# A change to a kernel

A Trainium2 kernel in raw Bass. Each change is traced through the code before it is run; then its result is given, and at the end why.

## The inputs

From the reference program:

~~~python
D_MODEL = 1024
BATCH = 1
SEQ = 256
DEPTH = 4
N_MIXERS = 3
EXPAND = 2
D_INNER = EXPAND * D_MODEL
CONF_KERNEL = 31
SHORT_KERNEL = 3
FOX_HEADS = 16
FOX_HEAD_DIM = D_INNER // FOX_HEADS
Q_BLOCK = 128
NORM_EPS = 1e-6
N_A = (DEPTH + 2) // 3
N_B = (DEPTH + 1) // 3
N_C = DEPTH // 3
DEPTH_2 = 1
HEAD_DIM = 64
REL_BUCKETS = 32
REL_MAX_DIST = 2048
A_HEADS = 8
A_IDX_HEADS = 4
A_IDX_DIM = 64
A_TOPK_MAX = 256
B_HEADS = 8
B_KV_HEADS = 2
B_GROUP = B_HEADS // B_KV_HEADS
B_CMP_LEN = 32
B_CMP_STRIDE = 16
B_SEL_LEN = 64
B_SEL_TOPK_MAX = 16
B_WINDOW = 512
B_Q_BLOCK = 64
C_GROUPS = ((128, 1), (512, 4), (2048, 16))
C_HEADS_PER_GROUP = 4
C_HEADS = C_HEADS_PER_GROUP * len(C_GROUPS)
C_PAD = 2048
REL_HEADS = A_HEADS + B_HEADS + C_HEADS
D_FF = ((8 * D_MODEL + 3 * 256 - 1) // (3 * 256)) * 256
IN_TOTAL = sum(IN_SIZES)
_gather_rows = jax.vmap(lambda a, i: a[i])
_drawn_inputs = setup_inputs
def setup_inputs(seed=0):
    out = dict(first_inputs(seed))
    for name, value in second_inputs(seed + 1).items():
        if name != "x":
            out[name + "_2"] = value
    return out
def setup_inputs(seed=0):
    import zlib
    import numpy as np
    out = dict(_drawn_inputs(seed))
    spreads = {}
    factors = {'a_conv_b': 3.17,
     'a_ln_b': 5.69,
     'b_q_norm': 3.242,
     'b_k_norm': 3.532,
     'qk_norm_g_2': 2.785}
    for name, (base, spread) in spreads.items():
        noise = np.random.default_rng([zlib.crc32(name.encode()), seed]).standard_normal(out[name].shape)
        drawn = base * np.exp(spread * noise) if base else spread * noise
        out[name] = jnp.asarray(drawn.astype(out[name].dtype))
    for name, factor in factors.items():
        out[name] = (out[name] * factor).astype(out[name].dtype)
    return out
~~~

## The kernel

This version passes the check below. Parts that the changes do not touch are left out, as marked.

~~~python
from contextlib import ExitStack
import numpy as np
import concourse.bass as bass
from concourse import mybir
F32 = mybir.dt.float32
F32R = mybir.dt.float32r
ALU = mybir.AluOpType
ACT = mybir.ActivationFunctionType
AX = mybir.AxisListType.X
P = 128
S = 256
TB = S // P
D = 1024
KD = D // P
# ... lines 15 to 20 left out
TAPS_POOL = TAPS - TAPS_DVE
# ... lines 22 to 61 left out
    for tb in range(TB):
# ... lines 63 to 78 left out
def program(nc, t, out):
    ctx = ExitStack()
    with ctx:
        place = [(nc.sbuf_base + 31) // 32 * 32]
        def sb(name, cols, rows=P, dt=F32):
# ... lines 84 to 88 left out
        def sem(name):
            return ctx.enter_context(nc.semaphore(name))
        cst = sb("cst", C_END)
        ident = cst[:, C_ID:C_ID + P]
        ones = cst[:, C_ONE:C_ONE + P]
        blk64 = cst[:, C_B64:C_B64 + P]
        xT = sb("xT", KD * S)[:, :].rearrange("p (k t) -> p k t", t=S)
        sqb = sb("sqb", KD * S)[:, :].rearrange("p (k t) -> p k t", t=S)
# ... lines 97 to 99 left out
        std = sb("std", 2 * S)
        rr = sb("rr", 2 * S)
# ... lines 102 to 119 left out
        m_hl = over("m_hl", at_vb, 2 * KD)
        std_r = over("std_r", at_std, 2).rearrange("p k t -> p (k t)")
        def mixt(i):
            if i < 8:
                return sqb[:, i:i + 2, :]
# ... lines 125 to 131 left out
        small = sb("small", 256)
        s_r = over("s_r", place[0], 18).rearrange("p k t -> p (k t)")
        scratch = sb("scratch", 4608)
        qk_flat = qk[:, :, :, :].rearrange("p g a t -> p (g a t)")
        rows = qk_flat[:, 0:11 * P].rearrange("p (r c) -> p r c", c=P)
# ... lines 137 to 142 stand in the diff
        accp = scratch[:, 1924:1924 + 4 * S].rearrange("p (r a w) -> p r a w", a=2, w=S)
        sg = scratch[:, 2948:2948 + 2 * S].rearrange("p (r w) -> p r w", w=S)
        sq4 = scratch[:, 3460:3460 + 4 * S].rearrange("p (r w) -> p r w", w=S)
        Lb = scratch[:, 0:6 * 384].rearrange("p (r w) -> p r w", w=384)
        PT = scratch[:, 2304:2304 + 6 * 384].rearrange("p (r w) -> p r w", w=384)
        bank = [ctx.enter_context(nc.psum_tensor(f"bank{i}", [P, 512], F32)) for i in range(8)]
# ... lines 149 to 153 left out
        def norm_g(i, k):
            return cols[:, 8 * i + k:8 * i + k + 1]
# ... lines 156 to 158 left out
        eps = small[:, 0:1]
        gq = small[:, 1:6]
        fb = small[0:FH, 8:9]
        gate_s = small[:, 16:16 + TB * 24].rearrange("p (b n) -> p b n", b=TB)
        mstat = small[:, 64:64 + 18].rearrange("p (r n) -> p r n", r=3)
        nstat = small[:, 84:84 + 18].rearrange("p (r n) -> p r n", r=3)
        sstat = small[:, 104:104 + 18].rearrange("p (r n) -> p r n", r=3)
# ... lines 166 to 171 stand in the diff
        unit_loaded = [sem(f"unit_loaded{i}") for i in range(RING)]
        half_done = sem("half_done")
        hi_done = sem("hi_done")
        lo_dve = sem("lo_dve")
        lo_pool = sem("lo_pool")
        y_raw = sem("y_raw")
        y_hid = sem("y_hid")
        y_split = sem("y_split")
# ... lines 180 to 185 stand in the diff
        set_dve = sem("set_dve")
        tab_done = sem("tab_done")
        tab_copied = sem("tab_copied")
# ... lines 189 to 191 left out
        x_done = sem("x_done")
        sq_done = sem("sq_done")
        ss_done = sem("ss_done")
        std_done = sem("std_done")
        rr_done = sem("rr_done")
# ... lines 197 to 201 left out
        def wait(eng, s, value):
            if value > 0:
                eng.wait_ge(s, value)
# ... lines 205 to 241 left out
        def cut(u, by_columns, dve, plain=False, rows_of=None, cols_of=P):
# ... lines 243 to 271 left out
        def landed(eng, u):
            before = sum(len(units[v][1]) for v in range(u % RING, u + 1, RING))
            eng.wait_ge(unit_loaded[u % RING], 16 * before)
# ... lines 275 to 283 left out
        def hi_to(act, h_last):
            while hi_at[0] <= min(h_last, len(halves) - 1):
# ... lines 286 to 294 left out
                nc.scalar.copy(piece(whi, h)[:, :, 0:n], src).then_inc(hi_done, 1)
        def lo_to(eng, engine, at, mine, done, h_last):
            while at[0] <= min(h_last, len(halves) - 1):
                h = at[0]
                u, src, k, n, dve = halves[h]
                if is_split(h) and dve == mine:
                    eng.wait_ge(hi_done, n_hi[h])
# ... lines 302 to 316 left out
        NPH = 6
# ... lines 318 to 424 left out
        GAIN = [0, 2, 3, 1, 4, 5]
        rms_bank = [bank[7 if ph in (0, 2) else 3 if ph == 1 else 2] for ph in range(NPH)]
        def rms_square(act, ph, g):
            act.wait_ge(x_done, 4 * ph + g + 1)
            nc.scalar.activation(sqb[:, 2 * g:2 * g + 2, :], xT[:, 2 * g:2 * g + 2, :], ACT.Square).then_inc(sq_done, 1)
        sq_folded = sem("sq_folded")
        def rms_fold(dve, ph, i):
            dve.wait_ge(sq_done, 4 * ph + i + 2)
            wait(dve, sq_folded, 2 * ph - 1 if i else 0)
            nc.vector.tensor_tensor(sqb[:, 0:2, :], sqb[:, 0:2, :], sqb[:, 2 * i + 2:2 * i + 4, :], ALU.add).then_inc(sq_folded, 1)
# ... lines 435 to 438 left out
        def raw_high(act, ph, g):
            act.wait_ge(x_done, 4 * ph + g + 1)
            for k in (2 * g, 2 * g + 1):
                nc.scalar.activation(xh[:, k, :], xT[:, k, :], ACT.Identity, scale=norm_g(GAIN[ph], k)).then_inc(rh_done, 1)
        def raw_low(dve, ph, g):
            for k in (2 * g, 2 * g + 1):
                dve.wait_ge(rh_done, KD * RAW.index(ph) + k + 1)
                nc.vector.scalar_tensor_tensor(xl[:, k, :], xT[:, k, :], norm_g(GAIN[ph], k), xh[:, k, :].bitcast(F32),
                                               ALU.mult, ALU.subtract).then_inc(rl_done, 1)
# ... lines 448 to 465 stand in the diff
                nc.scalar.activation(gq[:, i:i + 1], cols[:, src:src + 1], ACT.Copy, scale=scale).then_inc(gq_done, 1)
        TABLES = ((0, 16), (16, 4), (20, 4), (24, 4))
        def tables_copy(act, vs):
            for v in vs:
                act.wait_ge(tab_done, v + 1)
                nc.scalar.copy(tabs[0:TABLES[v][1], v, :], bank[(2, 7)[v % 2]][0:TABLES[v][1], 0:TABLE]).then_inc(tab_copied, 1)
        def early_rows(pe):
            pe.wait_ge(early_rows_loaded, 16 * 7)
            nc.tensor.transpose(bank[5][:, 0:96], rows[0:96, 1, :], ident[0:96, 0:96]).then_inc(set_done, 1)
            for i in range(4):
                mm = nc.tensor.transpose(bank[6][:, 124 * i:124 * i + 124], rows[0:124, 3 + i, :], ident[0:124, 0:124])
            mm.then_inc(set_done, 1)
        def late_rows(pe):
            pe.wait_ge(late_rows_loaded, 16 * 14)
            pe.wait_ge(rows_copied, 3)
            nc.tensor.transpose(bank[6][:, 0:88], rows[0:88, 0, :], ident[0:88, 0:88])
            nc.tensor.transpose(bank[6][:, 184:232], rows[0:48, 2, :], ident[0:48, 0:48]).then_inc(set_done, 1)
            for i in range(4):
                mm = nc.tensor.transpose(bank[3][:, 124 * i:124 * i + 124], rows[0:124, 7 + i, :], ident[0:124, 0:124])
            mm.then_inc(set_done, 1)
        def tables(pe, vs):
# ... lines 487 to 490 left out
                pe.wait_ge(rest_loaded, 32)
                pe.wait_ge(tab_copied, 2)
            for v in vs:
# ... lines 494 to 517 stand in the diff
            act.wait_ge(ss_done, ph + 1)
            nc.scalar.activation(std[:, 0:S], rms_bank[ph][:, 0:S], ACT.Sqrt, scale=1.0 / D, bias=eps).then_inc(std_done, 1)
        def norm_high(act, ph, g, u):
            act.wait_ge(xr_done, KD * ph + 2 * g + 2)
            if ph == 1:
                act.wait_ge(half_done, u + 2 * g + 2)
            elif g < 3:
                act.wait_ge(raw_used, RAW_USED[ph] + g + 1)
            else:
                group_done(act, u)
            nc.scalar.copy(xh[:, 2 * g:2 * g + 2, :], sqb[:, 2 * g:2 * g + 2, :]).then_inc(xh_done, 1)
        def norm_low(dve, ph, g):
            dve.wait_ge(xh_done, 4 * RESPLIT.index(ph) + g + 1)
# ... lines 531 to 540 stand in the diff
        def rms_dve(dve, ph):
            dve.wait_ge(std_done, ph + 1)
            nc.vector.reciprocal(rr[:, 0:S], std[:, 0:S]).then_inc(rr_done, 1)
            dve.wait_ge(rr_done, ph + 1)
        def norm_dve_all(dve, ph, ks=range(KD)):
            for k in ks:
                nc.vector.scalar_tensor_tensor(sqb[:, k, :], xT[:, k, :], norm_g(GAIN[ph], k), rr[:, 0:S],
                                               ALU.mult, ALU.mult).then_inc(xr_done, 1)
        def raw_scale(dve, ph, i, g, u, to):
            group_done(dve, u)
            nc.vector.tensor_tensor(to.rearrange("p (a t) -> p a t", t=S), bank[g % 2][:, :].rearrange("p (a t) -> p a t", t=S),
                                    rr_both(), ALU.mult).then_inc(raw_ev, 1)
        def raw_wait(eng, ph, i):
            eng.wait_ge(raw_ev, RAW_EV[ph] + i + 1)
        def proj_raw(pe, g, u, ph, opens=False, ends=False):
            b = f_bank if g is None else take_bank(pe, g)
            for a, h in enumerate(hs(u)):
# ... lines 558 to 560 left out
                for k in range(KD):
                    if opens and a == 0:
                        pe.wait_ge(rl_done, KD * RAW.index(ph) + k + 1)
                    nc.tensor.matmul(o, wh[:, k, :], xh[:, k, :], start=(k == 0), stop=False)
                    nc.tensor.matmul(o, wh[:, k, :], xl[:, k, :], start=False, stop=False)
                    mm = nc.tensor.matmul(o, wl[:, k, :], xh[:, k, :], start=False, stop=(k == KD - 1))
                    if ends and h == last(u) and k in (1, 3, 5):
                        mm.then_inc(raw_used, 1)
                    if opens and a == 0 and k == KD - 3:
                        rms_pe(pe, ph)
                mm.then_inc(half_done, 1)
        def products(out, pairs):
            n = len(pairs)
            for i, ((lh, ll), (rh, rl)) in enumerate(pairs):
                nc.tensor.matmul(out, lh, rh, start=(i == 0), stop=False)
# ... lines 576 to 582 stand in the diff
                if is_split(h):
                    split_ready(pe, h)
                    wh, wl = piece(whi, h), piece(wlo, h)
                else:
                    landed(pe, u)
                for k in range(KD):
                    if first and a == 0 and is_split(h):
                        pe.wait_ge(xn_done, 4 * RESPLIT.index(ph) + k // 2 + 1)
                    elif first and a == 0:
                        pe.wait_ge(xr_done, KD * ph + k + 1)
                    if not is_split(h):
                        mm = nc.tensor.matmul(o, halves[h][1][:, k, :], sqb[:, k, :], start=(k == 0), stop=(k == KD - 1))
                        continue
                    nc.tensor.matmul(o, wh[:, k, :], xh[:, k, :], start=(k == 0), stop=False)
# ... lines 597 to 602 stand in the diff
            w = units[u][0]
            for tb in range(TB):
                for k in range(KD):
                    mm = nc.tensor.matmul(b[:, tb * S:tb * S + w], sqb[:, k, tb * P:(tb + 1) * P], raw(u, KD)[:, k, :],
                                          start=(k == 0), stop=(k == KD - 1))
# ... lines 608 to 613 left out
        def out_unit(pe, n, i, hi, lo, nk, ready, base):
            kb, g, u = n["out"][i]
            b = out_bank(n, g)
            if i == 0 and n.get("by_k"):
                for k in range(KD):
# ... lines 619 to 629 left out
            for a, h in enumerate(hs(u)):
# ... lines 631 to 633 left out
                for k in range(KD):
# ... lines 635 to 637 left out
                    first, end = kk == 0 and a == 0, kk == nk - 1
# ... lines 639 to 662 left out
        def group_done(eng, u):
            eng.wait_ge(half_done, last(u) + 1)
# ... lines 665 to 676 left out
        def out_dve(dve, n):
            end = n["out"][-1][0]
            for kb, g, u in n["out"]:
                if kb < end or g < 3:
                    dve_ahead(dve, u)
                if kb == end:
# ... lines 683 to 687 left out
                    nc.vector.tensor_tensor(xT[:, 2 * g:2 * g + 2, :], out_bank(n, g)[:, :].rearrange("p (a t) -> p a t", t=S),
                                            xT[:, 2 * g:2 * g + 2, :], ALU.add).then_inc(x_done, 1)
# ... lines 690 to 696 left out
        def out_dve_ffn(dve, n):
            for i, (g, us) in enumerate(n["out"]):
                dve_ahead(dve, us[-1])
                group_done(dve, us[-1])
                nc.vector.tensor_tensor(xT[:, 2 * i:2 * i + 2, :], bank[g % 2][:, :].rearrange("p (a t) -> p a t", t=S),
                                        xT[:, 2 * i:2 * i + 2, :], ALU.add).then_inc(x_done, 1)
        yr = sb("yr", 3 * S)[:, :].rearrange("p (r t) -> p r t", t=S)
        def y_slot(eng, m):
            wait(eng, y_split, m - 2)
            return yr[:, m % 3, :]
        def y_high(act, m, dst):
            act.wait_ge(y_raw, m + 1)
            nc.scalar.copy(dst, yr[:, m % 3, :]).then_inc(y_hid, 1)
# ... lines 710 to 721 left out
            group_done(act, u)
            nc.scalar.activation(zb[:, 2 * i:2 * i + 2, :], z_bank(n, i)[:, :].rearrange("p (a t) -> p a t", t=S),
                                 ACT.Silu).then_inc(sz_done, 1)
# ... lines 725 to 731 stand in the diff
                if c % 4 == 0 and c:
                    conf_z(act, n, c // 4 - 1)
                g, u = n["vg"][c]
# ... lines 735 to 747 left out
            def square(c):
                act.wait_ge(conv_done, j * KE + c + 1)
                wait(act, sqm_done, j * KE + c - 3)
                nc.scalar.activation(sq4[:, c % 4, :], yb[:, c, :], ACT.Square).then_inc(sqd_done, 1)
            sigmoid(0)
            for c in range(KE):
                act.wait_ge(u_done, j * KE + c + 1)
                for i in range(TAPS_POOL):
# ... lines 756 to 766 left out
                    bias = cols[:, ROWB + j * KE + c:ROWB + j * KE + c + 1] if i == 0 else 0.0
                    nc.scalar.activation(tmp[:, m % 4, :], src, ACT.Identity, scale=taps[:, j, k, c:c + 1],
                                         bias=bias).then_inc(tmp_done, 1)
                if j == 0 and c == 4:
                    write_skew(act)
                if c == 2:
                    act.wait_ge(m0_done, j + 1)
                    nc.scalar.activation(shift, bank[6][:, 0:S], ACT.Copy, scale=-1.0 / P).then_inc(shift_done, 1)
# ... lines 775 to 778 left out
            nc.scalar.activation(std[:, 0:S], std[:, 0:S], ACT.Sqrt, bias=eps).then_inc(lstd_done, 1)
            for c in range(KE + 2):
# ... lines 781 to 793 left out
                nc.scalar.activation(yb[:, c, :], yb[:, c, :], ACT.Silu, scale=lg, bias=lb).then_inc(act_done, 1)
# ... lines 795 to 800 left out
        def conf_pool(pool, n):
            j = n["j"]
            lo_pool_to(pool, last(n["vg"][0][1]))
            for c in range(KE):
                first = (j * KE + c) * TAPS_POOL
                for i in range(2, TAPS_POOL):
# ... lines 807 to 809 left out
                    pool.wait_ge(tmp_done, first + i + 1)
# ... lines 811 to 815 left out
                    if i >= 4:
                        pool.wait_ge(tap_done, first + (1 if i == 4 else 4 if i == 5 else i - 1))
                    a = tmp[:, (first + i - 2) % 4, :] if i < 4 else to
                    nc.gpsimd.tensor_tensor(to, a, tmp[:, (first + i) % 4, :], ALU.add)\
                        .then_inc(tap_done, 3 if i == 3 else 1)
                pool.wait_ge(tap_done, first + TAPS_POOL)
                nc.gpsimd.tensor_tensor(accp[:, c % 2, 0, :], accp[:, c % 2, 0, :], accp[:, c % 2, 1, :], ALU.add).then_inc(pool_sum, 1)
            for c in range(KE):
# ... lines 824 to 829 left out
                nc.gpsimd.tensor_tensor(y_slot(pool, n["y0"] + c), yb[:, c, :], zb[:, c, :], ALU.mult).then_inc(y_raw, 1)
            lo_pool_to(pool, last(n["out"][-1][2]))
        def conf_dve(dve, n):
            j = n["j"]
            for r in range(3):
# ... lines 835 to 841 stand in the diff
                g, u = n["vg"][0]
                raw_scale(dve, n["ph"], 0, g, u, bank[g % 2][:, :])
            def gated(c):
                g, u = n["vg"][c]
# ... lines 846 to 848 left out
                nc.vector.tensor_tensor(up[:, c % 3, TAPS - 1:UPW], bank[g % 2][:, 0:S], sg[:, c % 2, :],
                                        ALU.mult).then_inc(u_done, 1)
            def join(c):
                done = raw_done if c < 3 else conv_done
                dve.wait_ge(pool_sum, j * KE + c + 1)
                chain(dve, nc.vector.tensor_tensor(yb[:, c, :], acc[c % 2][:, 0, :], accp[:, c % 2, 0, :], ALU.add))
                nc.vector.tensor_tensor(yb[:, c, :], acc[c % 2][:, 1, :], yb[:, c, :], ALU.add).then_inc(done, 1)
                dve.wait_ge(done, 3 * j + c + 1 if c < 3 else j * KE + c + 1)
            gated(0)
            dve.wait_ge(rows_copied, 3)
            for c in range(KE + 1):
# ... lines 860 to 882 left out
                if c == 2:
                    dve.wait_ge(shift_done, j + 1)
                    for i in range(2):
                        dve.wait_ge(raw_done, 3 * j + i + 1)
                        nc.vector.tensor_tensor(yb[:, i, :], yb[:, i, :], shift, ALU.add).then_inc(conv_done, 1)
                if c == 3:
                    dve.wait_ge(raw_done, 3 * j + 3)
                    nc.vector.tensor_tensor(yb[:, 2, :], yb[:, 2, :], shift, ALU.add).then_inc(conv_done, 1)
# ... lines 891 to 895 left out
            nc.vector.scalar_tensor_tensor(std[:, 0:S], bank[6][:, 0:S], 1.0 / E, std[:, 0:S], ALU.mult, ALU.subtract).then_inc(var_done, 1)
            chain(dve, nc.vector.tensor_scalar(negm, bank[7][:, 0:S], -1.0 / E, None, ALU.mult))
            def centre(c):
                nc.vector.tensor_tensor(yb[:, c, :], yb[:, c, :], negm, ALU.add).then_inc(dc_done, 1)
# ... lines 900 to 902 left out
            chain(dve, nc.vector.reciprocal(rstd, std[:, 0:S]))
            for c in range(KE + 3):
# ... lines 905 to 910 left out
                if c < KE:
                    dve.wait_ge(dc_done, j * KE + c + 1)
                    nc.vector.tensor_tensor(yb[:, c, :], yb[:, c, :], rstd, ALU.mult).then_inc(dn_done, 1)
                if c >= 3:
                    y_low(dve, n["y0"] + c - 3, y_hi[:, c - 3, :], y_lo[:, c - 3, :])
            out_dve(dve, n)
# ... lines 917 to 924 stand in the diff
                if c == KE - 1:
                    mm.then_inc(mean_done, 1)
            def squares_of(c):
                pe.wait_ge(sqd_done, j * KE + c + 1)
                nc.tensor.matmul(bank[6][:, 0:S], ones, sq4[:, c % 4, :], start=(c == 0), stop=(c == KE - 1)).then_inc(sqm_done, 1)
            for c in range(KE):
# ... lines 931 to 942 stand in the diff
                    nc.tensor.matmul(bank[6][:, 0:S], ones, yb[:, 0, :], start=True, stop=True).then_inc(m0_done, 1)
                if c % 4 == 3:
                    i = c // 4
                    if i:
                        pe.wait_ge(sz_done, j * 8 + i)
                    proj_T(pe, *n["z"][i], at=z_bank(n, i))
# ... lines 949 to 954 left out
            proj_T(pe, *n["z"][4])
# ... lines 956 to 1007 left out
        def scores_dve(dve, A, j):
            job = A.jobs[j]
            r = j % 3
            for i, part in enumerate(job["parts"]):
# ... lines 1012 to 1017 left out
                for tb, (c0, c1) in enumerate(spans(part)):
                    bias = Lb[:, p % 6, c0:c1] if "lay" in part else part["bias"](tb)
# ... lines 1020 to 1022 left out
            dve.wait_ge(A.ttr_done, 2 * A.first[j + 1])
# ... lines 1024 to 1029 left out
            nc.vector.tensor_scalar(d, m, -1.0, 1e29, ALU.mult, ALU.min).then_inc(A.nm_done, 1)
        def exps_act(act, A, j):
# ... lines 1032 to 1034 left out
            for i, part in enumerate(job["parts"]):
                p = A.first[j] + i
                for tb, (c0, c1) in enumerate(spans(part)):
                    nm = nstat[:, r, tb:tb + 1] if job.get("joint") else nstat[:, r, 3 * tb + i:3 * tb + i + 1]
                    nc.scalar.activation(Lb[:, p % 6, c0:c1], Lb[:, p % 6, c0:c1], ACT.Exp, bias=nm, scale=1.0,
                                         accum_out=sstat[:, r, 3 * tb + i:3 * tb + i + 1]).then_inc(A.exp_done, 1)
        def norm_dve(dve, A, j):
# ... lines 1042 to 1044 left out
            dve.wait_ge(A.exp_done, 2 * A.first[j + 1])
# ... lines 1046 to 1073 left out
        def pt_act(act, A, j):
            for i, part in enumerate(A.jobs[j]["parts"]):
# ... lines 1076 to 1079 left out
                nc.scalar.copy(PT[0:rows_, p % 6, 0:w], bank[4 + p % 2][0:rows_, 0:w]).then_inc(A.pt_copied, 1)
# ... lines 1081 to 1123 left out
        def tile_ready(eng, n, G, b):
            if b < 3:
                eng.wait_ge(f_bk, 3 * G + b + 1)
# ... lines 1127 to 1137 left out
        def fox_act(act, n):
# ... lines 1139 to 1141 left out
            def gates_log(act):
                raw_wait(act, n["ph"], 0)
                nc.scalar.activation(fw[:, 0, :], fw[:, 1, :], ACT.Identity, bias=fb).then_inc(f_e, 1)
# ... lines 1145 to 1147 left out
                nc.scalar.activation(fw[:, 1, :], fw[:, 1, :], ACT.Exp, scale=-1.0).then_inc(f_e, 1)
                act.wait_ge(f_e, 3)
                nc.scalar.activation(fw[:, 1, :], fw[:, 1, :], ACT.Ln, bias=1.0).then_inc(f_e, 1)
            def root(stage):
                act.wait_ge(f_ss, 8 * stage + 8)
                nc.scalar.activation(ssr, bank[7][f_rows, :], ACT.Sqrt, scale=1.0 / FD, bias=eps[f_rows, :]).then_inc(f_std, 1)
            def high(stage):
                act.wait_ge(f_rr, stage + 1)
                nc.scalar.copy(rr_hl[stage][f_rows, :], rr[f_rows, :]).then_inc(f_hi, 1)
            for G in range(4):
                for i, u in enumerate(n["qk"][G]):
# ... lines 1159 to 1168 left out
                    if (G, i) == (1, 1):
                        act.wait_ge(f_ct, 1)
                        nc.scalar.copy(c_cols, bank[6][:, 0:TB * FH]).then_inc(f_cols, 1)
# ... lines 1172 to 1180 left out
                for b in range(4):
# ... lines 1182 to 1184 left out
                    nc.scalar.activation(fsq[b].rearrange("p (r t) -> p r t", t=S), qk[:, h:h + 2, G % 2, :], ACT.Square).then_inc(f_sq, 1)
            def evict(j):
# ... lines 1187 to 1190 left out
                for b in range(2):
# ... lines 1192 to 1194 left out
                    else:
                        nc.scalar.copy(vb[:, b, i * 4 * P:(i + 1) * 4 * P], bank[b][:, :]).then_inc(f_ev, 1)
# ... lines 1197 to 1215 left out
        def fox_dve(dve, n):
# ... lines 1217 to 1222 left out
            def scale(s):
# ... lines 1224 to 1721 left out
        def mixers_dve(dve, n):
# ... lines 1723 to 1755 left out
            for m in range(8):
# ... lines 1757 to 1764 left out
                else:
                    nc.vector.scalar_tensor_tensor(at, rel4[:, m % 4, 0:w], vflat[:, tb, V_IW + h:V_IW + h + 1], at,
                                                   ALU.mult, ALU.add).then_inc(i_a, 1)
            dve.wait_ge(i_a, 8)
            for tb in range(TB):
                at = isc[:, 0:P] if tb == 0 else isc[:, P:3 * P]
                mk = cst[:, C_MASK + P:C_MASK + S] if tb == 0 else cst[:, C_MASK:C_MASK + S]
                nc.vector.tensor_tensor(at, at, mk, ALU.add).then_inc(i_a, 1)
# ... lines 1773 to 1789 left out
            for tb in range(TB):
                at = slice(0, P) if tb == 0 else slice(P, 3 * P)
                nc.vector.tensor_scalar(amask[:, at], isc[:, at], -2.0e38, NEG, ALU.is_gt, ALU.mult).then_inc(i_m, 1)
            nc.vector.tensor_copy(ident_r, ident).then_inc(i_m, 1)
            dve.wait_ge(m_std, 1)
            nc.vector.reciprocal(rr[m_rows, :], std[m_rows, :]).then_inc(m_rr, 1)
# ... lines 1796 to 1798 left out
            nc.vector.scalar_tensor_tensor(kcT, kraw, cols[:, QK2 + 3:QK2 + 4], kstd, ALU.mult, ALU.mult).then_inc(k_fin, 1)
            dve.wait_ge(m_hi, 5)
            nc.vector.tensor_tensor(mrr[m_low, :], rr[m_rows, :], mrr[m_rows, :].bitcast(F32), ALU.subtract).then_inc(m_lo, 1)
            gain = {0: cols[:, QK2 + 1:QK2 + 2], AQ: gq[:, 1:2], BQ: gq[:, 2:3], KS: cols[:, QK2 + 3:QK2 + 4],
                    CQ: gq[:, 3:4], CK: cols[:, QK2 + 5:QK2 + 6]}
            def scale(m, q, b):
# ... lines 1805 to 1809 left out
                nc.vector.scalar_tensor_tensor(flat, flat, gcol, b[:, 0:wd], ALU.mult, ALU.mult).then_inc(m_n, 1)
# ... lines 1811 to 1820 left out
            for j in range(NJ + 2):
# ... lines 1822 to 1830 left out
                if j >= 2 and jobs[j - 2]["half"] == 1:
                    tile = jobs[j - 2]["tile"]
                    dve.wait_ge(AM.pv_done, AM.first[j - 1])
# ... lines 1834 to 1836 left out
            for p, (h, _, _, _) in enumerate(n["br"]):
# ... lines 1838 to 1841 left out
                nc.vector.tensor_tensor(gt, gt, br_bank(p)[:, :].rearrange("p (a t) -> p a t", t=S), ALU.mult).then_inc(br_used, 1)
                dve.wait_ge(br_used, p + 1)
                if 4 <= p < 8:
                    nc.vector.tensor_tensor(gt, gt, mixt(2 * (p - 4)), ALU.add).then_inc(br_sum, 1)
                if p >= 8:
                    dve.wait_ge(br_sum, p - 7)
                    nc.vector.tensor_tensor(gt, gt, mixt(2 * (p - 4)), ALU.add).then_inc(mixed, 1)
# ... lines 1849 to 1858 left out
        def mixers_pe(pe, n):
# ... lines 1860 to 1875 left out
            for i, (kind, g, u) in enumerate(n["in"]):
                if i < 4:
                    proj_raw(pe, g, u, n["ph"], i == 0, i == 3)
                elif kind == "nat":
                    if i == 4:
                        pe.wait_ge(xr_done, KD * n["ph"] + KD)
# ... lines 1882 to 1914 left out
                if i == 9:
# ... lines 1916 to 1918 left out
                    for g2 in range(B_G):
                        nc.tensor.transpose(bank[5][0:NCMP, 64 + 64 * g2:128 + 64 * g2], vcT[0:64, g2 * NCMP:(g2 + 1) * NCMP],
                                            ident[0:64, 0:64]).then_inc(k_mm, 1)
# ... lines 1922 to 1982 left out
        def ffn_dve(dve, n):
            rms_dve(dve, n["ph"])
            for i, (g, u) in enumerate(n["gu"]):
# ... lines 1986 to 1996 left out
                nc.vector.tensor_tensor(y_slot(dve, n["y0"] + i), src[:, S:2 * S], sg[:, i % 2, :], ALU.mult).then_inc(y_raw, 1)
# ... lines 1998 to 2008 left out
        row_src = [("a_norm", 0, 0, 16), ("b_norm", 0, 16, 8), ("c_norm", 0, 24, 8), ("norm1_g_2", 0, 32, 8), ("norm2_g_2", 0, 40, 8)]
        block = ctx.enter_context(nc.Block())
        @block.sync
        def _(sp):
            def load(dst, src, done):
                sp.dma_start(dst, src).then_inc(done, 16)
# ... lines 2015 to 2018 left out
            def early_load():
                for i, name in enumerate(("a_conv_b", "a_ln_g", "a_ln_b")):
                    load(rows[32 * i:32 * i + 32, 1, :], t[name].rearrange("a (k p) -> (a k) p", p=P), early_rows_loaded)
                for i in range(4):
                    taps_load(i, early_rows_loaded)
            def late_load():
                for name, r, r0, nr in row_src[1:]:
                    load(rows[r0:r0 + nr, r, :], t[name].rearrange("a (k p) -> (a k) p", p=P), late_rows_loaded)
                load(rows[48:49, 0, :], t["b_q_norm"], late_rows_loaded)
                load(rows[49:50, 0, :], t["b_k_norm"], late_rows_loaded)
                for i in range(2):
                    load(rows[50:56, 0, i * HD:(i + 1) * HD], t["qk_norm_g_2"][0], late_rows_loaded)
                load(rows[56:88, 0, :], t["nsa_cmp_pos_2"][0].rearrange("w (l q) d -> (w l) (q d)", q=2), late_rows_loaded)
                load(rows[0:48, 2, :], t["c_conv_w"][0].rearrange("a (k p) -> (a k) p", p=P), late_rows_loaded)
                for i in range(4, 8):
                    taps_load(i, late_rows_loaded)
                load(hot, t["hot"], table_loaded)
                load(small[0:32, 224:224 + HEADS2], t["rel_bias_2"], table_loaded)
                load(cst[:, 2 * P:C_END], t["cst"][:, 2 * P:C_END], rest_loaded)
                load(fb, t["b_f_bias"].rearrange("a h -> h a"), rest_loaded)
# ... lines 2039 to 2046 stand in the diff
                    if is_split(h):
                        sp.wait_ge(hi_done, n_hi[h])
                        wait(sp, lo_dve, n_dve(h))
# ... lines 2050 to 2059 left out
        def _(pool):
            nc.gpsimd.memset(eps, EPS).then_inc(set_pool, 1)
            pool.wait_ge(set_pool, 1)
            nc.gpsimd.memset(small[32:33, 224:224 + HEADS2], 1.0).then_inc(set_pool, 1)
            pool.wait_ge(set_pool, 2)
            conf_pool(pool, conf0)
            lo_pool_to(pool, last(short["out"][-1][2]))
            conf_pool(pool, conf1)
# ... lines 2068 to 2083 stand in the diff
            conf_pe(pe, conf1)
            mixers_pe(pe, mixers)
            ffn_pe(pe, ffn)
            for i in range(4):
                pe.wait_ge(x_done, 4 * NPH + i + 1)
                for a in range(2):
                    for tb in range(TB):
                        k = 2 * i + a
                        mm = nc.tensor.transpose(bank[2 + i][:, a * S + tb * P:a * S + (tb + 1) * P], xT[:, k, tb * P:(tb + 1) * P], ident)
# ... lines 2093 to 2101 stand in the diff
            conf_dve(dve, conf1)
# ... lines 2103 to 2115 stand in the diff
            short_act(act, short)
            conf_act(act, conf1)
            mixers_act(act, mixers)
            ffn_act(act, ffn)
            ov = out[0].rearrange("(b p) d -> p b d", p=P)
            for i in range(4):
                act.wait_ge(set_dve, 2 * i + 2)
                act.dma_start(ov[:, :, 2 * i * P:(2 * i + 2) * P], xnat[:, :, 2 * i * P:(2 * i + 2) * P]).then_inc(out_stored, 16)
# ... lines 2124 to 2144 left out
~~~

## The check

Each version is built for the chip and then run in the instruction-level simulator with its race detector on. The run must end, and the outputs must be finite and agree with the reference within bounds. A version can fail by a data race, a semaphore race, a deadlock, NaN or inf, wrong values, a read of memory that it has not written, or a refusal by the build. The simulator fills memory that was never written with NaN and refuses most reads of bytes that still belong to an earlier tile.

## Change 1, to the kernel above

~~~diff
--- before.py
+++ after.py
@@ -137,6 +137,7 @@
         hot = qk_flat[0:33, 11 * P:11 * P + 4 * TABLE]
         tabs = qk_flat[0:16, 11 * P + 4 * TABLE:11 * P + 8 * TABLE].rearrange("p (v j) -> p v j", j=TABLE)
         xnat = yb[:, 0:8, :].rearrange("p k t -> p (k t)").rearrange("p (b d) -> p b d", b=TB)
+        x_diag = qk_flat[:, 4480:4480 + S]
         UPW = TAPS - 1 + S
         up = scratch[:, 0:3 * UPW].rearrange("p (r w) -> p r w", w=UPW)
         tmp = scratch[:, 900:900 + 4 * S].rearrange("p (r w) -> p r w", w=S)
@@ -166,6 +167,8 @@
         fstat = small[:, 124:124 + 18].rearrange("p (r n) -> p r n", r=3)
         jstat = small[:, 144:144 + 12].rearrange("p (r n) -> p r n", r=3)
         best = small[:, 160:160 + 2 * 8].rearrange("p (r n) -> p r n", r=2)
+        x_part = small[:, 208:212].rearrange("p (i b) -> p i b", b=TB)
+        x_total, x_std, x_rstd, x_warm = small[:, 212:214], small[:, 214:216], small[:, 216:218], small[:, 218:219]
         ident_loaded, gain_loaded, x_loaded = sem("ident_loaded"), sem("gain_loaded"), [sem(f"x_loaded{i}") for i in range(2)]
         early_rows_loaded, late_rows_loaded = sem("early_rows_loaded"), sem("late_rows_loaded")
         table_loaded, rest_loaded = sem("table_loaded"), sem("rest_loaded")
@@ -180,6 +183,8 @@
         xr_done = sem("xr_done")
         xh_done = sem("xh_done")
         set_done = sem("set_done")
+        gain_tr, diag_done, rstd_spread, raw_tr = sem("gain_tr"), sem("diag_done"), sem("rstd_spread"), sem("raw_tr")
+        x_by_act = sem("x_by_act")
         rows_copied = sem("rows_copied")
         gq_done = sem("gq_done")
         set_pool = sem("set_pool")
@@ -448,18 +453,18 @@
         def rr_both():
             return rr[:, 0:S].unsqueeze(1).to_broadcast((P, 2, S))
         def gain_copy(act):
-            act.wait_ge(set_done, 5)
+            act.wait_ge(gain_tr, 1)
             nc.scalar.copy(cols[:, 0:16], bank[4][:, 0:16]).then_inc(rows_copied, 1)
         def early_rows_copy(act):
-            act.wait_ge(set_done, 6)
+            act.wait_ge(set_done, 1)
             nc.scalar.copy(cols[:, 88:184], bank[5][:, 0:96]).then_inc(rows_copied, 1)
-            act.wait_ge(set_done, 7)
+            act.wait_ge(set_done, 2)
             nc.scalar.copy(convw[:, 0:496], bank[6][:, 0:496]).then_inc(rows_copied, 1)
         def late_rows_copy(act):
-            act.wait_ge(set_done, 8)
+            act.wait_ge(set_done, 3)
             nc.scalar.copy(cols[:, 16:88], bank[6][:, 16:88])
             nc.scalar.copy(cols[:, 184:232], bank[6][:, 184:232]).then_inc(rows_copied, 1)
-            act.wait_ge(set_done, 9)
+            act.wait_ge(set_done, 4)
             nc.scalar.copy(convw[:, 496:992], bank[3][:, 0:496]).then_inc(rows_copied, 1)
             act.wait_ge(rows_copied, 4)
             for i, (src, scale) in enumerate(((FQ, FD ** -0.5), (QK2, HD ** -0.5), (QK2 + 2, HD ** -0.5), (QK2 + 4, HD ** -0.5))):
@@ -494,24 +499,64 @@
                 h0, nh = TABLES[v]
                 nc.tensor.matmul(bank[(2, 7)[v % 2]][0:nh, 0:TABLE], small[0:33, 224 + h0:224 + h0 + nh],
                                  hot[:, v * TABLE:(v + 1) * TABLE], start=True, stop=True).then_inc(tab_done, 1)
-        def full_norm_act(act, ph):
-            for g in range(0 if ph == 0 else 3, 4):
-                rms_square(act, ph, g)
-            if ph == 0:
-                gain_copy(act)
-            act.wait_ge(ss_done, ph + 1)
-            nc.scalar.activation(std[:, 0:S], rms_bank[ph][:, 0:S], ACT.Sqrt, scale=1.0 / D, bias=eps).then_inc(std_done, 1)
-            if ph == 0:
-                early_rows_copy(act)
-        def full_norm_dve(dve, ph):
-            dve.wait_ge(std_done, ph + 1)
-            nc.vector.reciprocal(rr[:, 0:S], std[:, 0:S]).then_inc(rr_done, 1)
-            dve.wait_ge(rr_done, ph + 1)
-            if ph == 0:
-                dve.wait_ge(rows_copied, 1)
+        def halves_of(i):
+            return slice(i * D // 2, (i + 1) * D // 2)
+        def first_norm_act(act):
+            nc.scalar.activation(x_warm, eps, ACT.Sqrt)
+            for i in range(2):
+                act.wait_ge(x_loaded[i], 16)
+                nc.scalar.activation(sqb[:, 2 * i:2 * i + 2, :].rearrange("p k t -> p (k t)"), xnat[:, 0, halves_of(i)], ACT.Square,
+                                     accum_out=x_part[:, i, 0:1]).then_inc(sq_done, 1)
+                if i == 0:
+                    gain_copy(act)
+            act.wait_ge(ss_done, 1)
+            nc.scalar.activation(x_std, x_total, ACT.Sqrt, scale=1.0 / D, bias=eps).then_inc(std_done, 1)
+            for i in range(1, 4):
+                raw_copied(act, nc.scalar.copy, i).then_inc(x_by_act, 1)
+            early_rows_copy(act)
+        def first_norm_dve(dve):
+            for i in range(2):
+                dve.wait_ge(x_loaded[i], 16)
+                at = xnat[:, 1, halves_of(i)]
+                nc.vector.scalar_tensor_tensor(sqb[:, 4 + 2 * i:6 + 2 * i, :].rearrange("p k t -> p (k t)"), at, 1.0, at, ALU.mult, ALU.mult,
+                                               accum_out=x_part[:, i, 1:2]).then_inc(sq_done, 1)
+            dve.wait_ge(sq_done, 4)
+            nc.vector.tensor_tensor(x_total, x_part[:, 0, :], x_part[:, 1, :], ALU.add).then_inc(ss_done, 1)
+            dve.wait_ge(std_done, 1)
+            nc.vector.reciprocal(x_rstd, x_std).then_inc(rr_done, 1)
+            dve.wait_ge(rr_done, 1)
+            for tb in range(TB):
+                nc.vector.tensor_scalar(x_diag[:, tb * P:(tb + 1) * P], ident, x_rstd[:, tb:tb + 1], None, ALU.mult).then_inc(diag_done, 1)
+            raw_copied(dve, nc.vector.tensor_copy, 0).then_inc(x_done, 1)
+            dve.wait_ge(rows_copied, 1)
+            dve.wait_ge(x_done, 1)
             for k in range(KD):
-                nc.vector.scalar_tensor_tensor(sqb[:, k, :], xT[:, k, :], norm_g(GAIN[ph], k), rr[:, 0:S],
-                                               ALU.mult, ALU.mult).then_inc(xr_done, 1)
+                if k == 0:
+                    dve.wait_ge(rstd_spread, 1)
+                elif k % 2 == 0:
+                    dve.wait_ge(x_by_act, k // 2)
+                nc.vector.scalar_tensor_tensor(sqb[:, k, :], xT[:, k, :], norm_g(GAIN[0], k), bank[7][:, 0:S], ALU.mult, ALU.mult)\
+                    .then_inc(xr_done, 1)
+        RAW_X = (2, 3, 5, 6)
+        def raw_copied(eng, copy, i):
+            eng.wait_ge(raw_tr, i + 1)
+            return copy(xT[:, 2 * i:2 * i + 2, :], bank[RAW_X[i]][:, :].rearrange("p (a t) -> p a t", t=S))
+        def first_norm_pe(pe):
+            pe.wait_ge(ident_loaded, 16)
+            pe.wait_ge(gain_loaded, 16)
+            nc.tensor.transpose(bank[4][:, 0:16], rows[0:16, 0, :], ident[0:16, 0:16]).then_inc(gain_tr, 1)
+            for i in range(4):
+                pe.wait_ge(x_loaded[i // 2], 16)
+                for a in range(2):
+                    for tb in range(TB):
+                        k = 2 * i + a
+                        mm = nc.tensor.transpose(bank[RAW_X[i]][:, a * S + tb * P:a * S + (tb + 1) * P], xnat[:, tb, k * P:(k + 1) * P], ident)
+                mm.then_inc(raw_tr, 1)
+            pe.wait_ge(diag_done, 2)
+            nc.tensor.matmul(bank[7][:, 0:S], ones, x_diag, start=True, stop=True).then_inc(rstd_spread, 1)
+        def between_halves(pe):
+            pe.wait_ge(x_by_act, 3)
+            early_rows(pe)
         def rms_act(act, ph):
             rms_square(act, ph, 3)
             raw_high(act, ph, 3)
@@ -531,10 +576,9 @@
             nc.vector.tensor_tensor(xl[:, 2 * g:2 * g + 2, :], sqb[:, 2 * g:2 * g + 2, :],
                                     xh[:, 2 * g:2 * g + 2, :].bitcast(F32), ALU.subtract).then_inc(xn_done, 1)
         def rms_pe(pe, ph):
-            if ph:
-                pe.wait_ge(sq_folded, 2 * ph)
-            for k in range(KD) if ph == 0 else (0, 1, 6, 7):
-                if ph == 0 or k == 6:
+            pe.wait_ge(sq_folded, 2 * ph)
+            for k in (0, 1, 6, 7):
+                if k == 6:
                     pe.wait_ge(sq_done, 4 * ph + k // 2 + 1)
                 mm = nc.tensor.matmul(rms_bank[ph][:, 0:S], ones, sqb[:, k, :], start=(k == 0), stop=(k == 7))
             mm.then_inc(ss_done, 1)
@@ -576,7 +620,7 @@
                 nc.tensor.matmul(out, lh, rl, start=False, stop=False)
                 mm = nc.tensor.matmul(out, ll, rh, start=False, stop=(i == n - 1))
             return mm
-        def proj_T(pe, g, u, first=False, ph=0, at=None):
+        def proj_T(pe, g, u, first=False, ph=0, at=None, between=None):
             b = at if at is not None else take_bank(pe, g)
             for a, h in enumerate(hs(u)):
                 o = b[:, a * S:(a + 1) * S]
@@ -597,6 +641,8 @@
                     nc.tensor.matmul(o, wh[:, k, :], xl[:, k, :], start=False, stop=False)
                     mm = nc.tensor.matmul(o, wl[:, k, :], xh[:, k, :], start=False, stop=(k == KD - 1))
                 mm.then_inc(half_done, 1)
+                if between and a == 0:
+                    between(pe)
         def proj_N(pe, g, u):
             b = take_bank(pe, g)
             landed(pe, u)
@@ -725,7 +771,7 @@
         def conf_act(act, n):
             j = n["j"]
             if j == 0:
-                full_norm_act(act, n["ph"])
+                first_norm_act(act)
             else:
                 rms_act(act, n["ph"])
             def sigmoid(c):
@@ -835,7 +881,7 @@
                 nc.vector.memset(up[:, r, 0:TAPS - 1], 0.0).then_inc(pad_done, 1)
             dve.wait_ge(pad_done, 3 * j + 3)
             if j == 0:
-                full_norm_dve(dve, n["ph"])
+                first_norm_dve(dve)
             else:
                 rms_dve(dve, n["ph"])
                 norm_dve_all(dve, n["ph"])
@@ -917,8 +963,7 @@
         def conf_pe(pe, n):
             j = n["j"]
             if j == 0:
-                rms_pe(pe, n["ph"])
-                early_rows(pe)
+                first_norm_pe(pe)
             def sum_of(c):
                 pe.wait_ge(conv_done, j * KE + c + 1)
                 mm = nc.tensor.matmul(bank[7][:, 0:S], ones, yb[:, c, :], start=(c == 0), stop=(c == KE - 1))
@@ -931,12 +976,12 @@
                 if j == 1 and c == 0:
                     proj_raw(pe, *n["vg"][c], n["ph"], True)
                 else:
-                    proj_T(pe, *n["vg"][c], c == j, n["ph"])
-                if j == 0 and c == 0:
+                    proj_T(pe, *n["vg"][c], c == j, n["ph"], between=between_halves if (j, c) == (0, 0) else None)
+                if j == 0 and c == 1:
                     late_rows(pe)
-                elif j == 0 and c < 3:
+                if j == 0 and 1 <= c < 3:
                     tables(pe, (2 * c - 2, 2 * c - 1))
-                elif j == 0 and c == 3:
+                if j == 0 and c == 3:
                     pe.wait_ge(tab_copied, 4)
                 if c == 3:
                     pe.wait_ge(raw_done, 3 * j + 1)
@@ -2039,8 +2084,6 @@
             load(cst[:, 0:2 * P], t["cst"][:, 0:2 * P], ident_loaded)
             for i in range(2):
                 load(xnat[:, :, i * D // 2:(i + 1) * D // 2], xv[:, :, i * D // 2:(i + 1) * D // 2], x_loaded[i])
-            name, r, r0, nr = row_src[0]
-            load(rows[r0:r0 + nr, r, :], t[name].rearrange("a (k p) -> (a k) p", p=P), gain_loaded)
             for u, (_, parts) in enumerate(units):
                 if u >= RING:
                     h = last(u - RING)
@@ -2068,16 +2111,6 @@
             lo_pool_to(pool, len(halves) - 1)
         @block.tensor
         def _(pe):
-            pe.wait_ge(ident_loaded, 16)
-            for i in range(4):
-                pe.wait_ge(x_loaded[i // 2], 16)
-                for a in range(2):
-                    for tb in range(TB):
-                        k = 2 * i + a
-                        mm = nc.tensor.transpose(bank[i][:, a * S + tb * P:a * S + (tb + 1) * P], xnat[:, tb, k * P:(k + 1) * P], ident)
-                mm.then_inc(set_done, 1)
-            pe.wait_ge(gain_loaded, 16)
-            nc.tensor.transpose(bank[4][:, 0:16], rows[0:16, 0, :], ident[0:16, 0:16]).then_inc(set_done, 1)
             conf_pe(pe, conf0)
             fox_pe(pe, fox)
             short_pe(pe, short)
@@ -2093,9 +2126,6 @@
                 mm.then_inc(set_done, 1)
         @block.vector
         def _(dve):
-            for i in range(4):
-                dve.wait_ge(set_done, i + 1)
-                nc.vector.tensor_copy(xT[:, 2 * i:2 * i + 2, :], bank[i][:, :].rearrange("p (a t) -> p a t", t=S)).then_inc(x_done, 1)
             conf_dve(dve, conf0)
             fox_dve(dve, fox)
             short_dve(dve, short)
@@ -2103,13 +2133,15 @@
             mixers_dve(dve, mixers)
             ffn_dve(dve, ffn)
             for i in range(4):
-                dve.wait_ge(set_done, 10 + i)
+                dve.wait_ge(set_done, 5 + i)
                 src = bank[2 + i][:, :].rearrange("p (a b d) -> p b a d", a=2, b=TB)
                 dst = xnat[:, :, 2 * i * P:(2 * i + 2) * P].rearrange("p b (a d) -> p b a d", a=2)
                 for tb in range(TB):
                     nc.vector.tensor_copy(dst[:, tb, :, :], src[:, tb, :, :]).then_inc(set_dve, 1)
         @block.scalar
         def _(act):
+            name, r, r0, nr = row_src[0]
+            act.dma_start(rows[r0:r0 + nr, r, :], t[name].rearrange("a (k p) -> (a k) p", p=P)).then_inc(gain_loaded, 16)
             act.wait_ge(set_pool, 1)
             conf_act(act, conf0)
             fox_act(act, fox)
~~~

### Trace

1. The diff, hunk by hunk.
- `x_diag` is `qk_flat[:, 4480:4736]`.
- `x_part`, `x_total`, `x_std`, `x_rstd`, `x_warm` take `small` columns 208 to 218.
- New semaphores are `gain_tr`, `diag_done`, `rstd_spread`, `raw_tr`, `x_by_act`.
- The row-copy waits on `set_done` become 1, 2, 3, 4, and gain uses `gain_tr`.
- `full_norm_*` becomes `first_norm_act/dve/pe`, with raw banks 2, 3, 5, 6, the spread 1/rms in bank 7 and `between_halves`.
- `rms_pe` loses its phase 0 branch.
- `proj_T` gains `between`.
- `conf_act`, `conf_dve` and `conf_pe` call the new functions; `late_rows` moves to c = 1.
- The gain DMA moves from sync to the scalar queue.
- The starting PE transposes and the four DVE copies with `then_inc(x_done, 1)` are removed.
- Final DVE waits become `set_done, 5 + i`.

2. Space in `small`. `best` ends at 176, the rel_bias table starts at 224, and the new columns lie in 208 to 218. Lines 156 to 158 are left out, but the printed names do not overlap. `x_diag` follows `tabs`, which ends at 1408 + 8·TABLE. TABLE is left out; a value of 384 gives 4480 exactly.

3. Are the operands of the square sums legal and ready? ACT reads `xnat[:, 0, 0:512]` after `x_loaded[0]` reaches 16 and writes `sqb` slots 0,1; for i = 1 it writes slots 2,3. DVE writes slots 4,5 and 6,7. Each is 512 columns. The accumulators land in `x_part[:, i, 0]` and `x_part[:, i, 1]`. `x_warm` reads `eps` after ACT's `set_pool` wait of 1. DVE waits `sq_done` 4, so all four parts are in before `x_total`. Then `ss_done` 1, Sqrt, `std_done` 1, reciprocal, and `rr_done` 1 before `x_rstd` is read. The same-engine read-after-write that the Trainium skill's VectorE page warns of is covered by these waits.

4. Spreading 1/rms. `x_diag` is ident times a column per token block. The ones matmul gives every partition the value for token t, which is the required factor. PE waits `diag_done` 2, and DVE waits `rstd_spread` 1 before reading bank 7. The one PSUM tensor input per scalar_tensor_tensor is legal; `xT` is in SBUF.

5. Raw transposes. PE fills banks 2, 3, 5, 6 for i = 0..3, `raw_tr` 1..4. DVE copies i = 0; ACT copies 1, 2, 3 and raises `x_by_act`. In the norm loop k = 0 has waited `x_done` 1; k = 2, 4, 6 wait `x_by_act` 1, 2, 3. Each reads a slot already copied. Does `early_rows` overwrite bank 5 or 6 too soon? `pe.wait_ge(x_by_act, 3)` stands in front of it, and banks 2 and 3 are covered by that wait with the DVE chain behind `xr_done`.

6. Does ACT block PE around `between_halves`? ACT stops in `early_rows_copy` on `set_done` 1, raised after half 0 of the first `proj_T`. That half waits `xr_done` if it is unsplit; the printed first norm never calls `norm_high`, so the unsplit path fits. Whether half 0 is unsplit is decided in left-out lines. `x_by_act` 3 is raised before ACT reaches that wait, so no cycle shows.

7. `set_done` counting. Early rows give 1 and 2; late rows give 3 and 4; the final output transposes give 5..8. The copy waits 1, 2, 3, 4 and `5 + i` agree. The gain transpose and raw transposes no longer count there.

8. `sq_done` counting. Phase 0 gives 2 from ACT and 2 from DVE, total 4, so `4 * ph + i + 2` in `rms_fold` keeps its base. `ss_done`, `std_done`, `rr_done` each rise by one, and `xr_done` by 8, as before.

9. `x_done` counting. The removed block ran four copies, each `.then_inc(x_done, 1)`, so phase 0 left 4. The replacement is `raw_copied(dve, nc.vector.tensor_copy, 0).then_inc(x_done, 1)`, one increment. The other three go to `.then_inc(x_by_act, 1)`. Phase 0 now leaves 1. Are the consumers rebased? `rms_square` and `raw_high` still say `act.wait_ge(x_done, 4 * ph + g + 1)`, and no hunk touches them.

10. First trips after the first mixer. `out_dve` for conf0 adds one per g at the last kb: 1 + 4 = 5. For ph = 1, g = 0 needs 5, now met only by the fourth addition. g = 1 needs 6, g = 2 needs 7, g = 3 needs 8. The next increments come from fox's own `out_dve`, which depends on fox's norm. That norm needs `ss_done` 2, which `rms_pe(1)` raises after `sq_folded` 2 and `sq_done` 8; those come from the squares that stand behind `x_done` 6 to 8. Nothing can raise the count.

11. Could left-out lines supply three more? The last trip gives a check on the count: the PE tail waits `x_done, 4 * NPH + i + 1` with NPH = 6, so i = 3 needs 28. Old sum: 4 + 6·4 = 28, an exact fit with four per phase. New sum: 1 + 24 = 25. A hidden source of three would have been surplus before, and the printed additions in `out_dve` and `out_dve_ffn` are one per group. The `then_inc` amount on the new line is plainly 1.

12. Does anything fail before that? `late_rows` after c = 1 waits `rows_copied` 3, given by gain plus two early copies. It writes bank 6 after ACT has copied the early rows out, and bank 3 after `x_by_act` 3. The table matmul into bank 7 comes after `proj_T` has waited for `xr_done`, hence after DVE's reads. `yb` is overwritten by `join` on DVE, long after `raw_tr` 4 and the squares are awaited. ACT's place for `late_rows_copy` is left out. The gain DMA waits for nothing, and PE waits `gain_loaded` 16. No earlier race shows in the printed lines.

13. Weighing. The first mixer can run through, with a correct first norm as far as printed. Then ACT waits in phase 1 on `x_done` 6 while the count stands at 5, and PE and DVE wait behind it. This holds on every schedule. The forecast is a hang of the simulated run, from the three `x_done` increments lost to `x_by_act`.

Verdict before the run: it deadlocks (chance of passing: 4 in 100).

### Result

The version deadlocked.

~~~text
DeadlockException: Deadlock detected!
simulate(): machine quiescent with 32 timeline(s) still parked — deadlock:
  core 0 I-13947: parked on SemWait { wait: SyncWait { sync_type: semaphore, id: 112, ant_name: Some("hi_done"), wait_mode: sem_ge_imm, wait_value: Some(14), wait_reg: None }, receive_overhead_ns: 7 }
  core 0 I-1498: parked on SemWait { wait: SyncWait { sync_type: semaphore, id: 112, ant_name: Some("hi_done"), wait_mode: sem_ge_imm, wait_value: Some(18), wait_reg: None }, receive_overhead_ns: 35 }
[cut]
~~~

## Trying a fix

Steps 9 to 11 found it: `x_done` stands three short. ACT alone raises `hi_done`, so waits for 14 and 18 likely starve behind its `x_done` wait; the message is cut. Restoring the base of four on DVE's copy spares every `4 * ph` consumer.

~~~diff
--- before.py
+++ after.py
@@ -528,7 +528,7 @@
             for tb in range(TB):
                 nc.vector.tensor_scalar(x_diag[:, tb * P:(tb + 1) * P], ident, x_rstd[:, tb:tb + 1], None, ALU.mult).then_inc(diag_done, 1)
-            raw_copied(dve, nc.vector.tensor_copy, 0).then_inc(x_done, 1)
+            raw_copied(dve, nc.vector.tensor_copy, 0).then_inc(x_done, 4)
             dve.wait_ge(rows_copied, 1)
-            dve.wait_ge(x_done, 1)
+            dve.wait_ge(x_done, 4)
             for k in range(KD):
                 if k == 0:
~~~

Phase 0 leaves `x_done` at 4, so the first output addition gives 5 and the tail reaches 28. The count no longer proves ACT's copies landed, but DVE waits `x_by_act` 3 before finishing the norm, and later readers wait for DVE's additions. `tap_done` already takes an increment of 3. The remaining risk is a fault in later, left-out code that the hang hid, such as the moved `late_rows`; a pass is likely. Chance of passing: 85 in 100.

The patched version passed the check.

The run confirms the missing three: with the count restored, the first norm and the moved `late_rows` also pass, in the simulator and not on a chip. The patch cures the fault and adds no order. It gives up one meaning: the first 4 of `x_done` stands for DVE's copy alone, so ACT's copies rest on `x_by_act`. Lowering the bases in `rms_square`, `raw_high` and the tail should mend it too, provided that no left-out line waits on `x_done` with the old base; that was not run. Changing the wait from 1 to 4 changes nothing by itself here, since the one increment of 4 meets either value at the same moment. The printed part of the message names only `hi_done`, and that ACT alone raises it is read from the printed lines; what ties the hang to `x_done` is the pass with only its count restored.

## Why change 1 failed

The rule comes from the code: a later wait for a running total carries a base, here four `x_done` increments per phase, and the earlier phases have to leave the total that the base assumes. Before the change, the DVE loop in the vector block made all four raw copies and counted each of them, so the base held without any further wait.

A chip would hang too, since by the code no instruction supplies the missing increments; not run there.

The trace in hindsight. The forecast was right. Step 9 decided it, and steps 10 and 11 confirm it. Step 13's "The first mixer can run through" and its stop at `x_done` 6 rested on left-out ACT code: if ACT meets the g = 0 wait for 5 before it has made weights that the last output groups need, it parks earlier. The cut message does not decide this. Step 6's unsplit half and step 2's TABLE of 384 also rested on unseen lines. The patched version keeps both places as they were and passes, which supports the norm path and the layout in the simulator.

To carry over. When a change moves some increments of a running semaphore to a new one, add up what the phase leaves behind and compare it with every later wait whose base assumes the old total, the tail wait included.
